# A change to a kernel

A Trainium2 kernel in Tile for eight cores. Each change is traced through the code before it is run; then its result is given, and at the end why.

## The inputs

From the reference program:

~~~python
D_MODEL = 1024
BATCH = 1
SEQ = 256
DEPTH = 1
MOBA_HEAD_DIM = 64
MOBA_HEADS = (D_MODEL // 2) // MOBA_HEAD_DIM
MOBA_WIDTH = MOBA_HEADS * MOBA_HEAD_DIM
MOBA_BLOCK = 256
MOBA_TOPK = 3
Q_BLOCK = 128
GLA_HEADS = 4
GLA_VAL_DIM = (D_MODEL // 2) // GLA_HEADS
GLA_KEY_DIM = GLA_VAL_DIM // 2
GLA_VWIDTH = GLA_HEADS * GLA_VAL_DIM
GLA_KWIDTH = GLA_HEADS * GLA_KEY_DIM
GLA_GATE_RANK = 16
GLA_GATE_TAU = 16.0
GLA_CHUNK = 64
MIX_WIDTH = MOBA_WIDTH + GLA_VWIDTH
IN_COLS = 3 * MOBA_WIDTH + 2 * GLA_KWIDTH + 2 * GLA_VWIDTH + GLA_GATE_RANK
D_FF = 256 * ((8 * D_MODEL // 3 + 255) // 256)
CONV_WIDTH = 3
ROPE_THETA = 10000.0
EPS = 1e-6
kernel_name = "hymba_moba_gla_convglu"
_drawn_inputs = setup_float32
def setup_float32(seed: int = 0) -> dict:
    key = jax.random.key(0)
    ks = jax.random.split(key, 16)
    f32 = jnp.float32
    D, L = D_MODEL, DEPTH
    nrm = lambda k, shape, fan: jax.random.normal(k, shape, f32) * (fan ** -0.5)
    return {
        "x": jax.random.normal(ks[0], (BATCH, SEQ, D), f32),
        "attn_norm_g": 1.0 + 0.02 * jax.random.normal(ks[1], (L, D), f32),
        "w_in": nrm(ks[2], (L, D, IN_COLS), D),
        "w_gate_up": nrm(ks[3], (L, GLA_GATE_RANK, GLA_KWIDTH), GLA_GATE_RANK),
        "b_gate": 0.1 * jax.random.normal(ks[4], (L, GLA_KWIDTH), f32),
        "gla_norm_g": 1.0 + 0.02 * jax.random.normal(ks[5], (L, GLA_HEADS, GLA_VAL_DIM), f32),
        "w_out": nrm(ks[6], (L, MIX_WIDTH, D), MIX_WIDTH),
        "ffn_norm_g": 1.0 + 0.02 * jax.random.normal(ks[7], (L, D), f32),
        "w_ffn_up": nrm(ks[8], (L, D, 2 * D_FF), D),
        "conv_w": nrm(ks[9], (L, CONV_WIDTH, 2 * D_FF), CONV_WIDTH),
        "conv_b": 0.02 * jax.random.normal(ks[10], (L, 2 * D_FF), f32),
        "w_ffn_down": nrm(ks[11], (L, D_FF, D), D_FF),
        "final_norm_g": 1.0 + 0.02 * jax.random.normal(ks[12], (D,), f32),
    }
def setup_float32(seed=0):
    import zlib
    import numpy as np
    out = dict(_drawn_inputs(seed))
    spreads = {}
    factors = {'attn_norm_g': 2.83,
     'b_gate': 3.184,
     'gla_norm_g': 6.462,
     'ffn_norm_g': 4.105,
     'conv_b': 4.192,
     'final_norm_g': 2.892}
    for name, (base, spread) in spreads.items():
        noise = np.random.default_rng([zlib.crc32(name.encode()), seed]).standard_normal(out[name].shape)
        drawn = base * np.exp(spread * noise) if base else spread * noise
        out[name] = __import__('jax').numpy.asarray(drawn.astype(out[name].dtype))
    for name, factor in factors.items():
        out[name] = (out[name] * factor).astype(out[name].dtype)
    return out
def setup_inputs():
    return {k: jnp.asarray(v).astype(jnp.bfloat16) for k, v in setup_float32(0).items()}
~~~

## The kernel

This version passes the check below.

~~~python
import contextlib
import numpy as np
import ml_dtypes
import concourse.bass as bass
from concourse import mybir
BF = mybir.dt.bfloat16
F32 = mybir.dt.float32
AF = mybir.ActivationFunctionType
OP = mybir.AluOpType
AX = mybir.AxisListType
RG = [list(range(8))]
S = 256
EPS = 1e-6
FT = [(0, 128), (128, 128), (256, 96)]
def input_shard_spec():
    ax = ("core_a", "core_b", "hbm")
    return {"w_out": (None, None, ax), "w_ffn_down": (None, ax, None)}
def _consts():
    bf = ml_dtypes.bfloat16
    p = np.arange(128)[:, None]
    pos = np.arange(S, dtype=np.float64)[None, :]
    ang = pos / (10000.0 ** ((p % 32) / 32.0))
    sel = [(4 * (p % 16) + q == np.arange(64)[None, :]).astype(np.float32) for q in range(4)]
    j = np.arange(64)[None, :]
    sel += [((p % 16 == j // 4) & (p // 16 == 2 * (j % 4) + c)).astype(np.float32) for c in range(2)]
    k = np.arange(64)
    blk = np.where(k[:, None] // 4 == k[None, :] // 4, 1.0 / 1024, 0.0).astype(np.float32)
    return (np.concatenate([np.cos(ang), np.sin(ang)], 1).astype(bf),
            np.concatenate(sel, 1).astype(bf), blk)
def kernel(tc, ins, outs):
    nc = tc.nc
    dcs_np, sel_np, blk_np = _consts()
    dcs_d = nc.inline_tensor(dcs_np, name="c_dcs")
    sel_d = nc.inline_tensor(sel_np, name="c_sel")
    blk_d = nc.inline_tensor(blk_np, name="c_blk")
    pe, ve, ac, gp, sy = nc.tensor, nc.vector, nc.scalar, nc.gpsimd, nc.sync
    w_in = ins["w_in"][0].rearrange("(k p) c -> p k c", p=128)
    x_d = ins["x"][0]
    ET = mybir.EngineType
    with tc.sbuf_pool(name="sb", bufs=1) as P, tc.psum_pool(name="ps", bufs=1) as Q, \
            tc.manual_schedule(engines={ET.PE, ET.Activation, ET.DVE, ET.SP, ET.Pool}), contextlib.ExitStack() as stack:
        def sb(shape, dt, name):
            return P.tile(shape, dt, name=name)
        def ps(shape, dt, name, bank):
            return Q.tile(shape, dt, name=name, tag=f"b{bank}")
        xin = [sb([128, 1024], BF, f"x{i}") for i in range(2)]
        prm = sb([8, 128], BF, "prm")
        dcs = sb([128, 512], BF, "dcs")
        wA = sb([128, 8, 16], BF, "wA")
        wB = sb([128, 8, 2, 64], BF, "wB")
        wD = sb([128, 8, 2, 64], BF, "wD")
        wC = sb([128, 8, 4, 64], BF, "wC")
        gup = sb([17, 64], BF, "gup")
        gB = sb([128, 64], BF, "gB")
        sy.dma_start(out=xin[0][:], in_=x_d[0:128, :])
        pid = sy.partition_id()
        gpid = gp.partition_id()
        o64 = pid * 64
        hh = pid // 2
        oth = (hh * 4 + 1 - pid) * 64
        ac.dma_start(out=prm[:], in_=ins["attn_norm_g"][0].rearrange("(k p) -> k p", p=128))
        ac.dma_start(out=xin[1][:], in_=x_d[128:256, :])
        ac.preload_act_table_set("natural_log_exp_and_others")
        sy.dma_start(out=wA[:], in_=w_in[:, :, 3072:3088])
        sy.dma_start(out=wB[:, :, 0, :], in_=w_in[:, :, bass.ds(hh * 64 + 1536, 64)])
        sy.dma_start(out=wB[:, :, 1, :], in_=w_in[:, :, bass.ds(hh * 64 + 1792, 64)])
        sy.dma_start(out=gup[0:16, :], in_=ins["w_gate_up"][0][:, bass.ds(hh * 64, 64)])
        sy.dma_start(out=gup[16:17, :], in_=ins["b_gate"][:, bass.ds(hh * 64, 64)])
        sy.dma_start(out=wD[:, :, 1, :], in_=w_in[:, :, bass.ds(o64 + 512, 64)])
        sy.dma_start(out=dcs[:], in_=dcs_d[:])
        sy.dma_start(out=wD[:, :, 0, :], in_=w_in[:, :, bass.ds(o64, 64)])
        sy.dma_start(out=wC[:, :, 0, :], in_=w_in[:, :, bass.ds(o64 + 2560, 64)])
        sy.dma_start(out=wC[:, :, 1, :], in_=w_in[:, :, bass.ds(o64 + 2048, 64)])
        sy.dma_start(out=wC[:, :, 2, :], in_=w_in[:, :, bass.ds(oth + 2048, 64)])
        sy.dma_start(out=wC[:, :, 3, :], in_=w_in[:, :, bass.ds(o64 + 1024, 64)])
        gcol = sb([128, 1], BF, "gcol")
        sy.dma_start(out=gB[:], in_=ins["gla_norm_g"].rearrange("o h d -> o (h d)")[0, bass.ds(o64, 64)].partition_broadcast(128))
        wO = sb([128, 8, 128], BF, "wO")
        wo_d = ins["w_out"][0].rearrange("(s r q) d -> s q r d", s=2, q=64)
        for s in range(2):
            sy.dma_start(out=wO[s * 64:(s + 1) * 64], in_=wo_d[s])
        sy.dma_start(out=gcol[:], in_=ins["ffn_norm_g"].rearrange("o d -> d o")[bass.ds(pid * 128, 128), :])
        cvr = sb([8, 352], BF, "cvr")
        sy.dma_start(out=cvr[0:6, :], in_=ins["conv_w"][0].rearrange("j (h c) -> (j h) c", h=2)[:, bass.ds(pid * 352, 352)])
        sy.dma_start(out=cvr[6:8, :], in_=ins["conv_b"].rearrange("o (h c) -> (o h) c", h=2)[:, bass.ds(pid * 352, 352)])
        wU = [sb([128, 4, 2, 352], BF, f"wU{k}") for k in range(2)]
        wu_d = ins["w_ffn_up"][0].rearrange("(k p) (h c) -> p k h c", p=128, h=2)
        def load_up(k, h):
            sy.dma_start(out=wU[k][:, :, h, :], in_=wu_d[:, k * 4:k * 4 + 4, h, bass.ds(pid * 352, 352)])
        load_up(0, 0)
        load_up(0, 1)
        load_up(1, 0)
        load_up(1, 1)
        wF = sb([128, 3, 1024], BF, "wF")
        wf_d = ins["w_ffn_down"][0]
        sel = sb([128, 384], BF, "sel")
        blk = sb([64, 64], F32, "blk")
        fg = sb([64, 256], BF, "fg")
        one = sb([128, 128], BF, "one")
        ve.memset(one[:], 1.0)
        wrm = sb([128, 512], BF, "wrm")
        ve.memset(wrm[:], 0.0)
        eps = sb([128, 1], F32, "eps")
        ve.memset(eps[:], EPS)
        inv1k = sb([128, 1], BF, "inv1k")
        ve.memset(inv1k[:], 1.0 / 1024)
        lr = sb([17, 256], BF, "lr")
        ve.memset(lr[:], 1.0)
        c18 = sb([128, 192], BF, "c18")
        ve.memset(c18[:], 0.125)
        ident = sb([128, 128], BF, "ident")
        U = sb([128, 128], BF, "U")
        Bm = sb([128, 128], BF, "Bm")
        Dm = sb([128, 128], BF, "Dm")
        mneg = sb([128, 128], BF, "mneg")
        kh = sb([128, 4, 256], BF, "kh")
        msk = sb([128, 2, 192], BF, "msk")
        hs = [sb([128, 2, 258], BF, f"hs{t}") for t in range(3)]
        xsl = sb([128, 2, 128], BF, "xsl")
        csR = sb([128, 2, 256], F32, "csR")
        R = sb([128, 256], F32, "R")
        gp.affine_select(ident[:], one[:], [[1, 128]], OP.is_equal, 0.0, base=0, channel_multiplier=-1)
        gp.affine_select(U[:], one[:], [[1, 128]], OP.is_ge, 0.0, base=0, channel_multiplier=-1)
        gp.affine_select(Bm[:], one[:], [[32, 4], [0, 32]], OP.is_ge, 0.0, base=15, channel_multiplier=-1)
        gp.tensor_tensor(Dm[:], U[:], Bm[:], OP.subtract)
        gp.affine_select(mneg[:], wrm[:, 0:128], [[-1, 128]], OP.is_ge, 1e30, base=0, channel_multiplier=1)
        for h in range(4):
            ve.memset(kh[:, h], 0.0)
        dup = sb([128, 2, 64], BF, "dup")
        rot = sb([128, 2, 2, 32], BF, "rot")
        gp.affine_select(dup[:], wrm[:, 0:128].rearrange("p (c n) -> p c n", c=2), [[0, 2], [-1, 64]], OP.not_equal, 1.0,
                         base=0, channel_multiplier=1)
        gp.affine_select(dup[:], dup[:], [[0, 2], [-1, 64]], OP.not_equal, 1.0, base=-64, channel_multiplier=1)
        for c in range(2):
            gp.affine_select(rot[:, :, c, :], wrm[:, 0:64].rearrange("p (s n) -> p s n", s=2), [[-64, 2], [-1, 32]],
                             OP.not_equal, (-1.0, 1.0)[c], base=(-32, 0)[c], channel_multiplier=1)
        for r in range(2):
            gp.affine_select(msk[:, r, 0:128], c18[:, 0:128], [[64, 4], [1, 32]], OP.is_ge, 0.0, base=32 * r,
                             channel_multiplier=-1)
            gp.affine_select(msk[:, r, 128:192], c18[:, 0:64], [[64, 2], [1, 32]], OP.is_ge, 0.0, base=32 * r,
                             channel_multiplier=-1)
        for t in range(3):
            gp.memset(hs[t][:, :, 0:2], 0.0)
        def warm(n, bank):
            w = ps([128, 512], F32, f"wm{nc.next_id()}", bank)
            for _ in range(n):
                pe.matmul(w[:], lhsT=wrm[:, 0:128], rhs=wrm[:], start=True, stop=True)
        warm(4, 5)
        ss = sb([128, 2], F32, "ss")
        rs = sb([128, 2], F32, "rs")
        junk = sb([128, 1024], BF, "junk")
        xT = sb([128, 8, 256], BF, "xT")
        gat = sb([128, 8], F32, "gat")
        pg = ps([128, 8], BF, "pg", 7)
        pxT = [[ps([128, 4, 128], BF, f"pxT{i}{b}", ((0, 1), (3, 4))[i][b]) for b in range(2)] for i in range(2)]
        pxU = ps([128, 2, 128], BF, "pxU", 6)
        def tr(i, k):
            pe.transpose(pxU[:, k - 6, :] if i == 1 and k >= 6 else pxT[i][k // 4][:, k % 4, :], xin[i][:, k * 128:(k + 1) * 128], ident[:])
        def ev(i, b):
            ve.tensor_tensor(xT[:, 4 * b:4 * b + 4, i * 128:(i + 1) * 128], pxT[i][b][:],
                             gat[:, 4 * b:4 * b + 4].unsqueeze(2).to_broadcast([128, 4, 128]), OP.mult)
        pe.transpose(pg[:], prm[0:8, :], ident[0:8, 0:8])
        ve.tensor_copy(gat[:], pg[:])
        for i in range(2):
            for k in range(8):
                tr(i, k)
            ac.activation(junk[:], xin[i][:], AF.Square, accum_out=ss[:, i:i + 1])
        ev(0, 0)
        ev(0, 1)
        ev(1, 0)
        ve.tensor_tensor(xT[:, 4:6, 128:256], pxT[1][1][:, 0:2, :],
                         gat[:, 4:6].unsqueeze(2).to_broadcast([128, 2, 128]), OP.mult)
        def evk(k):
            ac.activation(xT[:, k, 128:256], pxU[:, k - 6, :], AF.Copy, scale=gat[:, k:k + 1])
        lms = sb([128, 2], F32, "lms")
        rs16 = sb([128, 2], BF, "rs16")
        nrs = sb([128, 2], F32, "nrs")
        ac.activation(lms[:], ss[:], AF.Ln, bias=eps[:], scale=1.0 / 1024)
        evk(6)
        ac.activation(rs16[:], lms[:], AF.Exp, scale=-0.5)
        evk(7)
        ac.activation(rs[:], lms[:], AF.Exp, scale=-0.5)
        R_p = ps([128, 256], F32, "R_p", 7)
        lz = ps([16, 256], F32, "lz", 2)
        def lzm(i, ks):
            for k in ks:
                pe.matmul(lz[:, i * 128:(i + 1) * 128], lhsT=wA[:, k, :], rhs=xT[:, k, i * 128:(i + 1) * 128],
                          start=(k == 0), stop=(k == 7))
        lzm(0, range(8))
        lzm(1, range(4))
        for i in range(2):
            pe.matmul(R_p[:, i * 128:(i + 1) * 128], lhsT=rs16[:, i:i + 1].to_broadcast([128, 128]), rhs=ident[:], start=True, stop=True)
        lzm(1, range(4, 8))
        ac.copy(R[:], R_p[:])
        ve.tensor_tensor(lr[0:16, :], lz[:], R[0:16, :], OP.mult)
        qk = ps([128, 256], F32, "qk", 4)
        def proj(ks):
            for k in ks:
                pe.matmul(qk[:], lhsT=wD[:, k].rearrange("p s c -> p (s c)"), rhs=xT[:, k, :], start=(k == 0), stop=(k == 7))
        gqk = ps([128, 256], F32, "gqk", 3)
        def gproj(ks):
            for k in ks:
                pe.matmul(gqk[:], lhsT=wB[:, k].rearrange("p s c -> p (s c)"), rhs=xT[:, k, :], start=(k == 0), stop=(k == 7))
        za = sb([128, 2, 64], F32, "za")
        rc = sb([128, 2, 256], BF, "rc")
        q2 = sb([64, 256], BF, "q2")
        kr = sb([64, 256], BF, "kr")
        ls = sb([128, 2, 2, 64], BF, "ls")
        gqs = sb([128, 256], BF, "gqs")
        rf = sb([128, 4], F32, "rf")
        qx = sb([128, 256], BF, "qx")
        kx = sb([128, 4, 256], BF, "kx")
        qh = sb([128, 256], BF, "qh")
        mx = sb([128, 2], F32, "mx")
        sm = sb([128, 2], F32, "sm")
        pr = sb([128, 384], BF, "pr")
        vn = sb([128, 2, 192], BF, "vn")
        ex = sb([128, 2, 64], F32, "ex")
        gs = sb([128, 2, 64], F32, "gs")
        AT = sb([128, 6, 2, 32], BF, "AT")
        ATf = AT[:].rearrange("p j r t -> p (j r t)")
        osq = sb([128, 2, 128], BF, "osq")
        ors = sb([128, 2], F32, "ors")
        yn = sb([128, 2, 128], BF, "yn")
        yT = sb([128, 256], BF, "yT")
        pt = sb([128, 384], BF, "pt")
        hv = [slice(i * 128, (i + 1) * 128) for i in range(2)]
        Y = sb([128, 8, 256], BF, "Y")
        X1 = sb([128, 8, 256], BF, "X1")
        SSs = [sb([128, 8], F32, f"SS{i}") for i in range(2)]
        xr = sb([128, 2, 128], BF, "xr")
        drs = [sb([128, 1024], BF, f"drecv{a}") for a in range(2)]
        FGs = [sb([64, 8, 256], BF, f"FG{a}") for a in range(2)]
        cc = stack.enter_context(tc.collective(
            replica_groups=RG, shared_outs=[t[:] for t in (Y, X1, *SSs, xr, *drs, *FGs)], sems=18))
        gproj(range(5))
        zn = ps([128, 2, 64], F32, "zn", 7)
        for i in range(2):
            pe.matmul(zn[:, i, :], lhsT=lr[:, i * 128:(i + 1) * 128], rhs=gup[:], start=True, stop=True)
        gproj(range(5, 8))
        ve.tensor_tensor(csR[:, 0], dcs[:, 0:256], R[:], OP.mult)
        gp.tensor_tensor(csR[:, 1], dcs[:, 256:512], R[:], OP.mult)
        ac.activation(za[:], zn[:], AF.Abs)
        ac.activation(za[:], za[:], AF.Exp, scale=-1.0)
        ac.activation(za[:], za[:], AF.Ln, bias=1.0)
        ve.tensor_tensor(gqs[:], gqk[:], R[:], OP.mult)
        ve.tensor_scalar(nrs[:], rs[:], -1.0, None, OP.mult)
        ve.tensor_scalar(lms[:], lms[:], -0.5, None, OP.mult)
        proj(range(5))
        gd = [ps([128, 256], F32, f"gd{s}", (0, 6)[s]) for s in range(2)]
        for s in (0, 1):
            hs_ = slice(64 * s, 64 * s + 64)
            pe.matmul(gd[s][:], lhsT=dup[hs_].rearrange("p c n -> p (c n)"), rhs=gqs[hs_, :], start=True, stop=True)
        proj(range(5, 8))
        gds = [sb([128, 256], BF, f"gds{s}") for s in range(2)]
        for s in (0, 1):
            ac.copy(gds[s][:], gd[s][:])
        for i in range(2):
            ve.scalar_tensor_tensor(ls[:, i], zn[:, i].unsqueeze(1).to_broadcast([128, 2, 64]), 0.0,
                                    za[:, i].unsqueeze(1).to_broadcast([128, 2, 64]), OP.min, OP.subtract)
        for c in range(2):
            ve.tensor_tensor(rc[:, c], qk[:], csR[:, c], OP.mult)
        G = ps([128, 2, 256], F32, "G", 1)
        l0, l1 = [ls[:, i].rearrange("p c d -> p (c d)") for i in range(2)]
        pe.matmul(G[:, 0, 0:128], lhsT=l0, rhs=U[:], start=True, stop=True)
        pe.matmul(G[:, 0, 128:256], lhsT=l0, rhs=one[:], start=True, stop=False)
        pe.matmul(G[:, 0, 128:256], lhsT=l1, rhs=U[:], start=False, stop=True)
        pe.matmul(G[:, 1, 0:128], lhsT=l0, rhs=Dm[:], start=True, stop=True)
        pe.matmul(G[:, 1, 128:256], lhsT=l1, rhs=Dm[:], start=True, stop=True)
        r_p = ps([128, 2, 64], F32, "r_p", 7)
        for i in range(2):
            for k in range(8):
                pe.matmul(r_p[:, i], lhsT=xT[:, k, i * 128:(i + 1) * 128], rhs=wC[:, k, 0, :], start=(k == 0), stop=(k == 7))
        qkr = [ps([64, 256], F32, f"qkr{s}", (2, 5)[s]) for s in range(2)]
        for c in range(2):
            for s in (1, 0):
                pe.matmul(qkr[s][:], lhsT=ident[:, 64 * s:64 * s + 64] if c == 0 else rot[:, s].rearrange("p a n -> p (a n)"),
                          rhs=rc[:, c], start=(c == 0), stop=(c == 1))
        G4 = G[:, 0].rearrange("p (j r t) -> p j r t", j=4, r=2)
        for r in range(2):
            lo = slice(64 * r, 64 * r + 64)
            ac.activation(rf[lo, :], G4[lo, :, r, 15], AF.Copy, scale=1.0 / 16)
        ac.activation(qx[:], G[:, 1], AF.Exp, scale=1.0 / 16)
        def kexp(j):
            n = 64 * (j + 1)
            ac.activation(kx[:, j, 0:n], G[:, 0, 0:n], AF.Exp, bias=rf[:, j:j + 1], scale=-1.0 / 16)
        def khat(j):
            n = 64 * (j + 1)
            ve.tensor_tensor(kh[:, j, 0:n], gds[1][:, 0:n], kx[:, j, 0:n], OP.mult)
        sc = [ps([128, 128 * (i + 1)], F32, f"sc{i}", (4, 2)[i])[:] for i in range(2)]
        def smax(i):
            ve.tensor_reduce(mx[:, i:i + 1], sc[i][:], AX.X, OP.min)
        def sexp(i):
            ac.activation(pr[:, 128 * i:128 * (2 * i + 1)], sc[i][:], AF.Exp, bias=mx[:, i:i + 1], scale=-1.0,
                          accum_out=sm[:, i:i + 1])
        v_p = [ps([128, 192], F32, f"v_p{i}", (3, 5)[i]) for i in range(2)]
        def vproj(i, ks=range(8)):
            for k in ks:
                pe.matmul(v_p[i][:], lhsT=xT[:, k, i * 128:(i + 1) * 128],
                          rhs=wC[:, k].rearrange("p s c -> p (s c)")[:, 64:256], start=(k == 0), stop=(k == 7))
        pA = [ps([128, 192], F32, f"pA{r}", (0, 6)[r]) for r in range(2)]
        def gscore(jc):
            for j, c in jc:
                for r in range(2):
                    lo = slice(64 * r, 64 * r + 64)
                    b = 2 * j + r
                    pe.matmul(pA[r][:, c * 32:(c + 1) * 32], lhsT=kh[lo, j, 128 * (c // 4):128 * (c // 4) + 128],
                              rhs=qh[lo, b * 32:(b + 1) * 32], start=True, stop=True)
        def amask(c0, c1):
            for r in range(2):
                ve.tensor_tensor(AT[:, c0:c1, r, :], pA[r][:, c0 * 32:c1 * 32].rearrange("p (j t) -> p j t", t=32),
                                 msk[:, r, c0 * 32:c1 * 32].rearrange("p (j t) -> p j t", t=32), OP.mult)
        def gateexp(i):
            ac.activation(ex[:, i], r_p[:, i], AF.Exp, scale=nrs[:, i:i + 1])
        def vals(i, c0, c1):
            ve.tensor_tensor(vn[:, i, c0:c1], v_p[i][:, c0:c1], rs[:, i:i + 1].to_broadcast([128, c1 - c0]), OP.mult)
        oy = [ps([128, (192, 128)[i]], F32, f"oy{i}", (1, 7)[i]) for i in range(2)]
        def osquare(i):
            ac.activation(osq[:, i], oy[i][:, 0:128], AF.Square, accum_out=ors[:, i:i + 1])
        def ors_ln(i):
            ac.activation(ors[:, i:i + 1], ors[:, i:i + 1], AF.Ln, bias=eps[:], scale=1.0 / 128)
        def ors_exp(i):
            ac.activation(ors[:, i:i + 1], ors[:, i:i + 1], AF.Exp, bias=lms[:, i:i + 1], scale=-0.5)
        def ynat(i):
            ve.scalar_tensor_tensor(yn[:, i, 64:128], oy[i][:, 0:64], ors[:, i:i + 1], gs[:, i], OP.mult, OP.mult)
        def ymoba(i):
            ve.tensor_tensor(yn[:, i, 0:64], oy[i][:, 128:192], sm[:, i:i + 1].to_broadcast([128, 64]), OP.mult)
        kexp(0)
        kexp(1)
        ve.tensor_tensor(qh[:], gds[0][:], qx[:], OP.mult)
        khat(0)
        khat(1)
        kexp(2)
        ac.copy(kr[:], qkr[1][:])
        ve.tensor_scalar(q2[:], qkr[0][:], -0.125, None, OP.mult)
        khat(2)
        kexp(3)
        vproj(0, range(2))
        gscore(((0, 0), (1, 1)))
        vproj(0, range(2, 4))
        amask(0, 2)
        khat(3)
        gateexp(0)
        gateexp(1)
        pe.matmul(sc[0], lhsT=ident[:], rhs=mneg[:], start=True, stop=False)
        pe.matmul(sc[1][:, 128:256], lhsT=ident[:], rhs=mneg[:], start=True, stop=False)
        pe.matmul(sc[0], lhsT=q2[:, 0:128], rhs=kr[:, 0:128], start=False, stop=True)
        pe.matmul(sc[1][:, 128:256], lhsT=q2[:, 128:256], rhs=kr[:, 128:256], start=False, stop=True)
        pe.matmul(sc[1][:, 0:128], lhsT=q2[:, 128:256], rhs=kr[:, 0:128], start=True, stop=True)
        vproj(0, range(4, 8))
        smax(0)
        smax(1)
        ac.activation(ex[:], ex[:], AF.Ln, bias=1.0)
        gscore(((2, 2), (2, 4), (3, 3), (3, 5)))
        sexp(0)
        vals(0, 0, 192)
        ac.activation(ex[:], ex[:], AF.Exp, scale=-1.0)
        sexp(1)
        amask(2, 6)
        ve.tensor_tensor(gs[:], r_p[:], gB[:].unsqueeze(1).to_broadcast([128, 2, 64]), OP.mult)
        vproj(1, range(3))
        pe.matmul(oy[0][:, 0:128], lhsT=ATf[:, 0:128], rhs=vn[:, 0, 0:128], start=True, stop=True)
        pt_p = ps([128, 128], BF, "pt_p", 4)
        pe.transpose(pt_p[:], pr[:, 0:128], ident[:])
        vproj(1, range(3, 8))
        osquare(0)
        ors_ln(0)
        ors_exp(0)
        ve.tensor_copy(pt[:, 0:128], pt_p[:])
        ve.reciprocal(sm[:, 0:1], sm[:, 0:1])
        for i in range(2):
            gp.tensor_copy(xsl[:, i, :], xin[i][:, bass.ds(gpid * 128, 128)])
        gp.tensor_tensor(gs[:], gs[:], ex[:], OP.mult)
        pe.matmul(oy[0][:, 128:192], lhsT=pt[:, 0:128], rhs=vn[:, 0, 128:192], start=True, stop=True)
        pt_q = ps([128, 256], BF, "pt_q", 2)
        for b in (1, 2):
            pe.transpose(pt_q[:, (b - 1) * 128:b * 128], pr[:, b * 128:(b + 1) * 128], ident[:])
        ve.reciprocal(sm[:, 1:2], sm[:, 1:2])
        vals(1, 0, 128)
        vals(1, 128, 192)
        pe.matmul(oy[1][:], lhsT=ATf[:, 128:256], rhs=vn[:, 0, 0:128], start=True, stop=False)
        pe.matmul(oy[1][:], lhsT=ATf[:, 256:384], rhs=vn[:, 1, 0:128], start=False, stop=True)
        ve.tensor_tensor(yn[:, 0, 0:64], oy[0][:, 128:192], sm[:, 0:1].to_broadcast([128, 64]), OP.mult)
        ynat(0)
        ve.tensor_copy(pt[:, 128:384], pt_q[:])
        yTp = ps([128, 256], BF, "yTp", 6)
        qv = [slice(q * 64, (q + 1) * 64) for q in range(4)]
        x1p = [ps([128, 64], F32, f"x1p{q}", (5, 1, 3)[q]) for q in range(3)]
        pe.transpose(yTp[:, hv[0]], yn[:, 0], ident[:])
        om1 = ps([128, 64], F32, "om1", 0)
        pe.matmul(om1[:], lhsT=pt[:, 128:256], rhs=vn[:, 0, 128:192], start=True, stop=False)
        pe.matmul(om1[:], lhsT=pt[:, 256:384], rhs=vn[:, 1, 128:192], start=False, stop=True)
        osquare(1)
        ors_ln(1)
        ors_exp(1)
        ve.tensor_copy(yT[:, hv[0]], yTp[:, hv[0]])
        ve.tensor_tensor(yn[:, 1, 0:64], om1[:], sm[:, 1:2].to_broadcast([128, 64]), OP.mult)
        ynat(1)
        warm(2, 2)
        for q in range(3):
            pe.matmul(x1p[q][:], lhsT=xsl[:, q // 2, :], rhs=ident[:, qv[q % 2]], start=True, stop=False)
        pe.transpose(yTp[:, hv[1]], yn[:, 1], ident[:])
        ve.tensor_copy(yT[:, hv[1]], yTp[:, hv[1]])
        ac.preload_act_table_set("abs_reciprocal_sqrt_and_small")
        gcf = sb([128, 1], F32, "gcf")
        def send(i, out, in_, **kw):
            n = cc.remote_dma_broadcast_einops(out, in_, remote_sem=cc.sems[i], **kw)
            cc.wait_inc(cc.sems[i], n, acquire=[out])
        for q in range(4):
            send((0, 9, 16, 17)[q], Y[:, :, qv[q]], yT[:, qv[q]], repeat="R p f -> S p R f")
        ve.tensor_copy(gcf[:], gcol[:])
        x1g = sb([128, 256], BF, "x1g")
        sqs = sb([128, 256], BF, "sqs")
        x1o = sb([128, 2, 8, 16], BF, "x1o")
        x1n = sb([128, 2, 128], BF, "x1n")
        ssp = ps([128, 2], F32, "ssp", 4)
        sso = [sb([128, 1], F32, f"sso{i}") for i in range(2)]
        def rowsq(i):
            pe.matmul(ssp[:, i:i + 1], lhsT=sqs[:, hv[i]], rhs=inv1k[:], start=True, stop=True)
            ve.tensor_copy(sso[i][:], ssp[:, i:i + 1])
        def outproj(q):
            for r in range(8):
                pe.matmul(x1p[q][:], lhsT=wO[:, r, :], rhs=Y[:, r, qv[q]], start=False, stop=(r == 7))
        def x1out(q):
            ve.tensor_tensor(x1g[:, qv[q]], x1p[q][:], gcf[:].to_broadcast([128, 64]), OP.mult)
            ac.activation(sqs[:, qv[q]], x1p[q][:], AF.Square)
        def x1own(q):
            ac.copy(x1o[:, :, 2 * q:2 * q + 2, :], x1p[q][:].rearrange("p (s a t) -> p a s t", a=2, t=16))
        for q in range(2):
            outproj(q)
            x1out(q)
        x1p.append(ps([128, 64], F32, "x1p3", 6))
        pe.matmul(x1p[3][:], lhsT=xsl[:, 1, :], rhs=ident[:, qv[1]], start=True, stop=False)
        cvT = sb([128, 3, 8], F32, "cvT")
        cvp = ps([128, 3, 8], BF, "cvp", 7)
        for t, (c0, cn) in enumerate(FT):
            pe.transpose(cvp[0:cn, t, :], cvr[:, c0:c0 + cn], ident[0:8, 0:8])
        ve.tensor_copy(cvT[:, 0:2, :], cvp[:, 0:2, :])
        ve.tensor_copy(cvT[0:96, 2, :], cvp[0:96, 2, :])
        def cv(t, j, h):
            cn = FT[t][1]
            return cvT[0:cn, t, j * 2 + h:j * 2 + h + 1]
        dg = sb([96, 2, 3, 96], BF, "dg")
        dg1 = sb([128, 3, 128], BF, "dg1")
        warm(1, 2)
        outproj(2)
        x1out(2)
        rowsq(0)
        outproj(3)
        x1out(3)
        for q in range(4):
            x1own(q)
        for i, sl in ((1, slice(0, 64)), (10, slice(64, 128)), (3, None), (2, hv[1])):
            if sl is None:
                send(i, SSs[0][:].unsqueeze(2), sso[0][:], repeat="R p f -> S p R f")
            else:
                send(i, X1[:, :, sl], x1g[:, sl], repeat="R p f -> S p R f")
        hT = [sb([128, 256], BF, f"hT{t}") for t in range(3)]
        hps = [[ps([128, 2, 128], F32, f"hp{t}{b}", (t, 6 - t)[b]) for b in range(2)] for t in range(2)]
        hp2 = [ps([128, 256], F32, f"hp2{h}", (2, 0)[h]) for h in range(2)]
        def hreg(t, h, lo, n):
            cn = FT[t][1]
            return hp2[h][0:cn, lo:lo + n] if t == 2 else hps[t][lo // 128][:, h, lo % 128:lo % 128 + n]
        def up(t, lo, n, hs_=(0, 1), ks=range(8)):
            c0, cn = FT[t]
            for h in hs_:
                for k in ks:
                    pe.matmul(hreg(t, h, lo, n), lhsT=wU[k // 4][:, k % 4, h, c0:c0 + cn], rhs=X1[:, k, lo:lo + n],
                              start=(k == 0), stop=(k == 7))
        up(0, 0, 64)
        up(0, 64, 64, (0,))
        rowsq(1)
        up(0, 64, 64, (1,))
        tot = [sb([128, 1], F32, f"tot{i}") for i in range(2)]
        def rsum(i):
            ve.tensor_reduce(tot[i][:], SSs[i][:], AX.X, OP.add)
        rsum(0)
        for j in range(3):
            ve.tensor_scalar(dg1[:, j, :], ident[:], cv(1, j, 0), None, OP.mult)
        for h in range(1):
            for j in range(3):
                ve.tensor_scalar(dg[:, h, j, :], ident[0:96, 0:96], cv(2, j, h), None, OP.mult)
        send(12, SSs[1][:].unsqueeze(2), sso[1][:], repeat="R p f -> S p R f")
        xnp = ps([128, 2, 128], BF, "xnp", 3)
        for a in range(2):
            pe.transpose(xnp[:, a, :], x1o[:, a].rearrange("p s t -> p (s t)"), ident[:])
        tot16 = [sb([128, 1], BF, f"tot16{i}") for i in range(2)]
        rbp = ps([128, 256], F32, "rbp", 7)
        rb = sb([128, 256], F32, "rb")
        def rstd(i):
            ac.activation(tot16[i][:], tot[i][:], AF.Abs_reciprocal_sqrt, bias=eps[:])
        def rbc(i):
            pe.matmul(rbp[:, hv[i]], lhsT=tot16[i][:].to_broadcast([128, 128]), rhs=ident[:], start=True, stop=True)
            ve.tensor_copy(rb[:, hv[i]], rbp[:, hv[i]])
        def scale(t, hs_, lo, n):
            cn = FT[t][1]
            if t == 2:
                ve.tensor_tensor(hs[t][0:cn, hs_, 2:258], hreg(t, hs_, 0, 256), rb[0:cn, :], OP.mult)
                return
            ve.tensor_tensor(hs[t][0:cn, hs_, 2 + lo:2 + lo + n], hreg(t, hs_, lo, n),
                             rb[0:cn, lo:lo + n].unsqueeze(1).to_broadcast([cn, 2, n]), OP.mult)
        gts = [sb([128, 256], BF, f"gt{t}") for t in range(3)]
        def silu(t, g, vbias):
            cn = FT[t][1]
            ac.activation(gts[t][0:cn, :], g, AF.Silu, bias=cv(t, 3, 0) if vbias else 0.0)
        def gate(t, v):
            cn = FT[t][1]
            v4, g4 = [y.rearrange("p (s a t) -> p s a t", a=2, t=16) for y in (v, gts[t][0:cn, :])]
            o4 = hT[t][0:cn, :].rearrange("p (a s t) -> p s a t", a=2, t=16)
            if t < 2:
                ve.tensor_tensor(o4, v4, g4, OP.mult)
            else:
                for a in range(2):
                    ve.scalar_tensor_tensor(o4[:, :, a, :], v4[:, :, a, :], cv(t, 3, 1), g4[:, :, a, :], OP.add, OP.mult)
        cw = [sb([128, 3, 256], BF, f"cw{t}") for t in range(2)]
        cg = sb([128, 256], BF, "cg")
        cg1 = sb([128, 128], BF, "cg1")
        cp = sb([128, 2, 128], BF, "cp")
        def taps(t, js=(2, 1, 0)):
            for j in js:
                f, b = (AF.Identity, cv(t, 3, 1)) if j == 2 else (AF.Copy, 0.0)
                ac.activation(cw[t][:, j, :], hs[t][:, 1, j:j + 256], f, bias=b, scale=cv(t, j, 1))
        def tapsum(t, js=(1, 0)):
            for j in js:
                ve.tensor_tensor(cw[t][:, 2, :], cw[t][:, 2, :], cw[t][:, j, :], OP.add)
        def gtap(j):
            if j == 2:
                ve.tensor_scalar(cg[:], hs[0][:, 0, 2:258], cv(0, 2, 0), cv(0, 3, 0), OP.mult, OP.add)
            else:
                ve.scalar_tensor_tensor(cg[:], hs[0][:, 0, j:j + 256], cv(0, j, 0), cg[:], OP.mult, OP.add)
        both = slice(0, 2)
        rstd(0)
        up(1, 0, 128, (0,), range(4))
        rsum(1)
        up(1, 0, 128, (0,), range(4, 7))
        rbc(0)
        rstd(1)
        up(1, 0, 128, (0,), range(7, 8))
        scale(0, both, 0, 128)
        up(1, 0, 128, (1,))
        ac.copy(x1n[:], xnp[:])
        send(4, xr[:], x1n[:], rearrange="R (S t) a d -> S (R t) a d", sizes=dict(t=16))
        ve.memset(wF[0:1, :, 0:1], 0.0)
        for t, (c0, cn) in enumerate(FT):
            sy.dma_start(out=wF[0:cn, t, :], in_=wf_d[c0:c0 + cn, :])
        sy.dma_start(out=sel[:], in_=sel_d[:])
        sy.dma_start(out=blk[:], in_=blk_d[:])
        sy.dma_start(out=fg[:], in_=ins["final_norm_g"].rearrange("(q j) -> q j", q=4).partition_broadcast(16))
        ac.preload_act_table_set("silu_and_others")
        for h in range(1, 2):
            for j in range(3):
                ve.tensor_scalar(dg[:, h, j, :], ident[0:96, 0:96], cv(2, j, h), None, OP.mult)
        up(0, 128, 128, (0,), range(4))
        rbc(1)
        up(0, 128, 128, (0,), range(4, 8))
        up(0, 128, 128, (1,))
        scale(1, both, 0, 128)
        gp.tensor_scalar(cg1[:], hs[1][:, 0, 2:130], cv(1, 2, 0), cv(1, 3, 0), OP.mult, OP.add)
        for j in (1, 0):
            gp.tensor_scalar(cp[:, j, :], hs[1][:, 0, j:j + 128], cv(1, j, 0), None, OP.mult)
            gp.tensor_tensor(cg1[:], cg1[:], cp[:, j, :], OP.add)
        scale(0, both, 128, 128)
        gtap(2)
        taps(0)
        up(1, 128, 128)
        gtap(1)
        scale(1, both, 128, 128)
        gtap(0)
        up(2, 0, 256)
        taps(1, (2,))
        silu(0, cg[:], False)
        taps(1, (1, 0))
        tapsum(0, (1,))
        scale(2, 0, 0, 256)
        tapsum(0, (0,))
        gate(0, cw[0][:, 2, :])
        hc1 = ps([128, 128], F32, "hc1", 7)
        for j in range(3):
            pe.matmul(hc1[:], lhsT=dg1[:, j, :], rhs=hs[1][:, 0, 128 + j:256 + j], start=(j == 0), stop=(j == 2))
        ac.activation(gts[1][:, 0:128], cg1[:], AF.Silu)
        ac.activation(gts[1][:, 128:256], hc1[:], AF.Silu, bias=cv(1, 3, 0))
        scale(2, 1, 0, 256)
        tapsum(1)
        gate(1, cw[1][:, 2, :])
        hc2 = [ps([96, 256], F32, f"hc2{h}", 1 + h) for h in range(2)]
        def conv_pe(h):
            for j in range(3):
                pe.matmul(hc2[h][:], lhsT=dg[:, h, j, :], rhs=hs[2][0:96, h, j:j + 256], start=(j == 0), stop=(j == 2))
        dps = [[[None, None], [None, None]], [[None, None], [None, None]]]
        DB = (((3, 4), (5, 6)), ((0, 7), (1, 2)))
        def down(t, a, hs_=(0, 1)):
            cn = FT[t][1]
            for h in hs_:
                for e in range(2):
                    if t == 0:
                        dps[a][h][e] = ps([128, 256], F32, f"dp{a}{h}{e}", DB[a][h][e])
                    pe.matmul(dps[a][h][e][:], lhsT=hT[t][0:cn, a * 128:(a + 1) * 128],
                              rhs=wF[0:cn, t, h * 512 + e * 256:h * 512 + e * 256 + 256], start=(t == 0), stop=(t == 2))
        conv_pe(0)
        down(0, 0)
        conv_pe(1)
        down(0, 1, (0,))
        silu(2, hc2[0][:], True)
        ac.preload_act_table_set("abs_reciprocal_sqrt_and_small")
        gate(2, hc2[1][:])
        for t, a, h in ((1, 0, 0), (1, 0, 1), (1, 1, 0), (2, 0, 0), (2, 0, 1), (2, 1, 0), (0, 1, 1), (1, 1, 1), (2, 1, 1)):
            down(t, a, (h,))
        od = outs[0][0].rearrange("(s a t) (q j) -> a (t q) s j", s=8, a=2, q=4)
        for a in range(2):
            ds_ = sb([128, 1024], BF, f"dsend{a}")
            for h in range(2):
                ve.tensor_copy(ds_[:, h * 512:h * 512 + 256], dps[a][h][0][:])
                ac.copy(ds_[:, h * 512 + 256:h * 512 + 512], dps[a][h][1][:])
                hs_ = slice(h * 512, h * 512 + 512)
                send(((5, 14), (6, 13))[a][h], drs[a][:, hs_], ds_[:, hs_], rearrange="R (S t) d -> S (R t) d", sizes=dict(t=16))
        fin = [ps([64, 256], F32, f"fin{a}", (3, 5)[a]) for a in range(2)]
        def resid(a):
            for c in range(2):
                pe.matmul(fin[a][:, c * 128:(c + 1) * 128], lhsT=sel[:, 256 + c * 64:320 + c * 64], rhs=xr[:, a, :],
                          start=(c == 0), stop=False)
        resid(0)
        fs = [sb([64, 1], F32, f"fs{a}") for a in range(2)]
        fr = [sb([64, 1], F32, f"fr{a}") for a in range(2)]
        ft = [ps([64, 1], F32, f"ft{a}", (4, 6)[a]) for a in range(2)]
        fj = [sb([64, 256], BF, f"fj{a}") for a in range(2)]
        fo = [sb([64, 256], BF, f"fo{a}") for a in range(2)]
        fw = [sb([64, 256], BF, f"fw{a}") for a in range(2)]
        def fsum(a, qs):
            for q in qs:
                pe.matmul(fin[a][:], lhsT=sel[:, q * 64:(q + 1) * 64], rhs=drs[a][:, q * 256:(q + 1) * 256], start=False, stop=(q == 3))
        def fsq(a):
            ac.activation(fj[a][:], fin[a][:], AF.Square, accum_out=fs[a][:])
        def fmean(a):
            pe.matmul(ft[a][:], lhsT=blk[:], rhs=fs[a][:], start=True, stop=True)
        def frstd(a):
            ac.activation(fr[a][:], ft[a][:], AF.Abs_reciprocal_sqrt, bias=eps[0:64])
        fsum(0, range(2))
        resid(1)
        fsum(0, range(2, 4))
        fsq(0)
        ve.tensor_tensor(fw[0][:], fin[0][:], fg[:], OP.mult)
        fsum(1, range(2))
        fmean(0)
        fsum(1, range(2, 4))
        frstd(0)
        ve.tensor_scalar(fo[0][:], fw[0][:], fr[0][:], None, OP.mult)
        fsq(1)
        ve.tensor_tensor(fw[1][:], fin[1][:], fg[:], OP.mult)
        fmean(1)
        frstd(1)
        ve.tensor_scalar(fo[1][:], fw[1][:], fr[1][:], None, OP.mult)
        for a, i, p0, p1, q in ((0, 7, 0, 32, sy), (0, 15, 32, 64, ac), (1, 8, 0, 32, sy), (1, 11, 32, 64, ac)):
            send(i, FGs[a][p0:p1], fo[a][p0:p1], repeat="R p f -> S p R f")
            q.dma_start(out=od[a, p0:p1], in_=FGs[a][p0:p1])
~~~

## The check

Each version is built for the chip and then run in the instruction-level simulator with its race detector on. The run must end, and the outputs must be finite and agree with the reference within bounds. A version can fail by a data race, a semaphore race, a deadlock, NaN or inf, wrong values, a read of memory that it has not written, or a refusal by the build. The simulator fills memory that was never written with NaN and refuses most reads of bytes that still belong to an earlier tile. Tile gives a tile its slot at its first write; tiles of one tag take their slots in the order in which the code first writes them, while other ready work may be reordered; a deadlock over slots is found when the kernel is built.

## Change 1, to the kernel above

~~~diff
--- before.py
+++ after.py
@@ -50,7 +50,8 @@
         wB = sb([128, 8, 2, 64], BF, "wB")
         wD = sb([128, 8, 2, 64], BF, "wD")
         wC = sb([128, 8, 4, 64], BF, "wC")
-        gup = sb([17, 64], BF, "gup")
+        gup = sb([128, 64], BF, "gup")
+        bB = sb([128, 64], BF, "bB")
         gB = sb([128, 64], BF, "gB")
         sy.dma_start(out=xin[0][:], in_=x_d[0:128, :])
         pid = sy.partition_id()
@@ -62,10 +63,10 @@
         ac.dma_start(out=xin[1][:], in_=x_d[128:256, :])
         ac.preload_act_table_set("natural_log_exp_and_others")
         sy.dma_start(out=wA[:], in_=w_in[:, :, 3072:3088])
+        sy.dma_start(out=gup[:], in_=ins["w_gate_up"][0][:, bass.ds(hh * 64, 64)].unsqueeze(0).to_broadcast([8, 16, 64]))
         sy.dma_start(out=wB[:, :, 0, :], in_=w_in[:, :, bass.ds(hh * 64 + 1536, 64)])
         sy.dma_start(out=wB[:, :, 1, :], in_=w_in[:, :, bass.ds(hh * 64 + 1792, 64)])
-        sy.dma_start(out=gup[0:16, :], in_=ins["w_gate_up"][0][:, bass.ds(hh * 64, 64)])
-        sy.dma_start(out=gup[16:17, :], in_=ins["b_gate"][:, bass.ds(hh * 64, 64)])
+        sy.dma_start(out=bB[:], in_=ins["b_gate"][0, bass.ds(hh * 64, 64)].partition_broadcast(128))
         sy.dma_start(out=wD[:, :, 1, :], in_=w_in[:, :, bass.ds(o64 + 512, 64)])
         sy.dma_start(out=dcs[:], in_=dcs_d[:])
         sy.dma_start(out=wD[:, :, 0, :], in_=w_in[:, :, bass.ds(o64, 64)])
@@ -104,8 +105,12 @@
         ve.memset(eps[:], EPS)
         inv1k = sb([128, 1], BF, "inv1k")
         ve.memset(inv1k[:], 1.0 / 1024)
-        lr = sb([17, 256], BF, "lr")
-        ve.memset(lr[:], 1.0)
+        m2 = sb([128, 2], F32, "m2")
+        bd = sb([128, 2, 64], BF, "bd")
+        wAT = sb([128, 128], BF, "wAT")
+        wG = sb([128, 8, 64], BF, "wG")
+        irs = sb([128, 2], F32, "irs")
+        dr = sb([128, 2, 128], BF, "dr")
         c18 = sb([128, 192], BF, "c18")
         ve.memset(c18[:], 0.125)
         ident = sb([128, 128], BF, "ident")
@@ -153,46 +158,44 @@
         gat = sb([128, 8], F32, "gat")
         pg = ps([128, 8], BF, "pg", 7)
         pxT = [[ps([128, 4, 128], BF, f"pxT{i}{b}", ((0, 1), (3, 4))[i][b]) for b in range(2)] for i in range(2)]
-        pxU = ps([128, 2, 128], BF, "pxU", 6)
-        def tr(i, k):
-            pe.transpose(pxU[:, k - 6, :] if i == 1 and k >= 6 else pxT[i][k // 4][:, k % 4, :], xin[i][:, k * 128:(k + 1) * 128], ident[:])
-        def ev(i, b):
-            ve.tensor_tensor(xT[:, 4 * b:4 * b + 4, i * 128:(i + 1) * 128], pxT[i][b][:],
-                             gat[:, 4 * b:4 * b + 4].unsqueeze(2).to_broadcast([128, 4, 128]), OP.mult)
+        def ev(i, k0, k1):
+            ve.tensor_tensor(xT[:, k0:k1, i * 128:(i + 1) * 128], pxT[i][k0 // 4][:, k0 % 4:k0 % 4 + k1 - k0, :],
+                             gat[:, k0:k1].unsqueeze(2).to_broadcast([128, k1 - k0, 128]), OP.mult)
+        ve.tensor_reduce(m2[:], ident[:].rearrange("p (m e r) -> p e m r", m=4, e=2), AX.XY, OP.add)
+        gp.tensor_tensor(bd[:], gup[:].unsqueeze(1).to_broadcast([128, 2, 64]), m2[:].unsqueeze(2).to_broadcast([128, 2, 64]), OP.mult)
         pe.transpose(pg[:], prm[0:8, :], ident[0:8, 0:8])
         ve.tensor_copy(gat[:], pg[:])
+        wap = ps([128, 128], BF, "wap", 6)
         for i in range(2):
             for k in range(8):
-                tr(i, k)
+                pe.transpose(pxT[i][k // 4][:, k % 4, :], xin[i][:, k * 128:(k + 1) * 128], ident[:])
+                if (i, k) == (1, 3):
+                    pe.transpose(wap[:], wA[:].rearrange("p k r -> p (k r)"), ident[:])
             ac.activation(junk[:], xin[i][:], AF.Square, accum_out=ss[:, i:i + 1])
-        ev(0, 0)
-        ev(0, 1)
-        ev(1, 0)
-        ve.tensor_tensor(xT[:, 4:6, 128:256], pxT[1][1][:, 0:2, :],
-                         gat[:, 4:6].unsqueeze(2).to_broadcast([128, 2, 128]), OP.mult)
-        def evk(k):
-            ac.activation(xT[:, k, 128:256], pxU[:, k - 6, :], AF.Copy, scale=gat[:, k:k + 1])
+        ev(0, 0, 4)
+        ev(0, 4, 6)
+        ve.tensor_copy(wAT[:], wap[:])
+        ev(0, 6, 8)
+        ev(1, 0, 4)
+        ev(1, 4, 8)
+        wGp = ps([128, 4, 2, 64], F32, "wGp", 2)
+        for m in range(4):
+            g = slice(32 * m, 32 * m + 32)
+            pe.matmul(wGp[:, m].rearrange("p e c -> p (e c)"), lhsT=wAT[g, :], rhs=bd[g].rearrange("p e c -> p (e c)"), start=True, stop=True)
         lms = sb([128, 2], F32, "lms")
         rs16 = sb([128, 2], BF, "rs16")
         nrs = sb([128, 2], F32, "nrs")
         ac.activation(lms[:], ss[:], AF.Ln, bias=eps[:], scale=1.0 / 1024)
-        evk(6)
         ac.activation(rs16[:], lms[:], AF.Exp, scale=-0.5)
-        evk(7)
+        ac.copy(wG[:], wGp[:].rearrange("p m e c -> p (m e) c"))
+        ac.activation(irs[:], lms[:], AF.Exp, scale=0.5)
         ac.activation(rs[:], lms[:], AF.Exp, scale=-0.5)
         R_p = ps([128, 256], F32, "R_p", 7)
-        lz = ps([16, 256], F32, "lz", 2)
-        def lzm(i, ks):
-            for k in ks:
-                pe.matmul(lz[:, i * 128:(i + 1) * 128], lhsT=wA[:, k, :], rhs=xT[:, k, i * 128:(i + 1) * 128],
-                          start=(k == 0), stop=(k == 7))
-        lzm(0, range(8))
-        lzm(1, range(4))
         for i in range(2):
             pe.matmul(R_p[:, i * 128:(i + 1) * 128], lhsT=rs16[:, i:i + 1].to_broadcast([128, 128]), rhs=ident[:], start=True, stop=True)
-        lzm(1, range(4, 8))
         ac.copy(R[:], R_p[:])
-        ve.tensor_tensor(lr[0:16, :], lz[:], R[0:16, :], OP.mult)
+        for i in range(2):
+            gp.tensor_scalar(dr[:, i, :], ident[:], irs[:, i:i + 1], None, OP.mult)
         qk = ps([128, 256], F32, "qk", 4)
         def proj(ks):
             for k in ks:
@@ -233,14 +236,22 @@
         FGs = [sb([64, 8, 256], BF, f"FG{a}") for a in range(2)]
         cc = stack.enter_context(tc.collective(
             replica_groups=RG, shared_outs=[t[:] for t in (Y, X1, *SSs, xr, *drs, *FGs)], sems=18))
-        gproj(range(5))
-        zn = ps([128, 2, 64], F32, "zn", 7)
-        for i in range(2):
-            pe.matmul(zn[:, i, :], lhsT=lr[:, i * 128:(i + 1) * 128], rhs=gup[:], start=True, stop=True)
-        gproj(range(5, 8))
+        zn = ps([128, 2, 64], F32, "zn", 0)
+        zm = sb([128, 2, 64], F32, "zm")
+        def zproj(i, ks):
+            for k in ks:
+                pe.matmul(zn[:, i, :], lhsT=xT[:, k, i * 128:(i + 1) * 128], rhs=wG[:, k, :], start=(k == 0), stop=False)
+        gproj(range(2))
+        zproj(0, range(8))
+        pe.matmul(zn[:, 0, :], lhsT=dr[:, 0, :], rhs=bB[:], start=False, stop=True)
+        zproj(1, range(8))
+        pe.matmul(zn[:, 1, :], lhsT=dr[:, 1, :], rhs=bB[:], start=False, stop=True)
+        gproj(range(2, 8))
         ve.tensor_tensor(csR[:, 0], dcs[:, 0:256], R[:], OP.mult)
         gp.tensor_tensor(csR[:, 1], dcs[:, 256:512], R[:], OP.mult)
-        ac.activation(za[:], zn[:], AF.Abs)
+        for i in range(2):
+            ac.activation(za[:, i], zn[:, i], AF.Abs, scale=rs[:, i:i + 1])
+            ve.tensor_scalar(zm[:, i], zn[:, i], 0.0, rs[:, i:i + 1], OP.min, OP.mult)
         ac.activation(za[:], za[:], AF.Exp, scale=-1.0)
         ac.activation(za[:], za[:], AF.Ln, bias=1.0)
         ve.tensor_tensor(gqs[:], gqk[:], R[:], OP.mult)
@@ -256,8 +267,8 @@
         for s in (0, 1):
             ac.copy(gds[s][:], gd[s][:])
         for i in range(2):
-            ve.scalar_tensor_tensor(ls[:, i], zn[:, i].unsqueeze(1).to_broadcast([128, 2, 64]), 0.0,
-                                    za[:, i].unsqueeze(1).to_broadcast([128, 2, 64]), OP.min, OP.subtract)
+            ve.tensor_tensor(ls[:, i], zm[:, i].unsqueeze(1).to_broadcast([128, 2, 64]),
+                             za[:, i].unsqueeze(1).to_broadcast([128, 2, 64]), OP.subtract)
         for c in range(2):
             ve.tensor_tensor(rc[:, c], qk[:], csR[:, c], OP.mult)
         G = ps([128, 2, 256], F32, "G", 1)
~~~

### Trace

1. The diff, hunk by hunk.
 - Tiles: `gup` grows from [17, 64] to [128, 64], and `bB` [128, 64] is new.
 - Loads: `gup` is loaded once from a [8, 16, 64] broadcast view. `bB` is loaded by `partition_broadcast(128)`. The bias row of the old `gup` goes.
 - Tiles again: `lr` and its memset go. `m2`, `bd`, `wAT`, `wG`, `irs` and `dr` come.
 - Transposes: `pxU` (bank 6) and `evk` go, so `pxT[1][1]` (bank 4) holds k = 4..7. `wap` takes bank 6, and `wGp` [128, 4, 2, 64] fp32 takes bank 2 in place of `lz`. Four matmuls over `wAT[g, :]` and `bd[g]` fill it. `wG`, `irs` and `dr` follow.
 - Gate: `zn` moves from bank 7 to bank 0 and is made by `zproj` plus a bias matmul. `zm` is new.
 - `ls` reads `zm` and `za` instead of `zn` and `za`.

2. Does the `gup` load put the right row on each partition? The view repeats 16 rows eight times, so partition p gets row p % 16. Source [8, 16, 64] and destination [128, 64] have 8192 elements each. The `fg` line has the same form: [16, 4, 256] into [64, 256]. The repeat is on the source, and the Trainium skill's DMA page allows a source to repeat. The leading count of 8 limits the number of DMA engines, which is only speed. `bB` has the form of `gB`. Each is written whole before its first reader.

3. What do `m2` and `bd` hold? In `"p (m e r) -> p e m r"` with m=4, e=2, r is 16. The XY sum leaves [128, 2], with `m2[p, e]` = 1 where (p // 16) % 2 = e. For p = 0 this is (1, 0), for p = 16 (0, 1), for p = 127 (0, 1). The output is fp32. `bd` is `gup` times that on GpSimd, all operands in SBUF. `ident` comes from GpSimd earlier, and `m2` from VectorE is a tracked dependency. Values are sound.

4. What does `wAT` hold? `wA` viewed as [128, 128] has column k*16 + r; its transpose puts that index on the partition. Partitions 32m..32m+31 therefore hold k = 2m and k = 2m+1. Multiplying by `bd[g]` gives, for e = 0, the r-sum for k = 2m, and for e = 1 that for k = 2m+1. At m = 0 this gives k = 0, 1; at m = 2, k = 4, 5; at m = 3, k = 6, 7. The copy `"p m e c -> p (m e) c"` files them in that order. `wap` is bf16 with an even unit-step output, as the transpose needs.

5. The four matmuls as TensorE runs them:
 `pe.matmul(wGp[:, m]..., lhsT=wAT[g, :], rhs=bd[g]..., start=True, stop=True)` with `g = slice(32 * m, 32 * m + 32)`.
 Operands start at partitions 0, 32, 64 and 96 with K = 32 and M = 128. The Trainium skill's TensorE page allows these starts, and says the row position follows from the SBUF start partition. They are thus four different row tiles of one tiling mode.
 Output bytes per partition: `wGp` is 4 * 2 * 64 * 4 = 2048 bytes, exactly one bank. m = 0 writes bytes 0..511, m = 1 writes 512..1023, m = 2 writes 1024..1535, m = 3 writes 1536..2047. All cover 128 partitions, so all four quadrants of bank 2.

6. Does anything keep those four apart in time? They are consecutive on the PE queue, with nothing between them. Different columns do not help: the Trainium skill's PSUM page says two TensorE writes from different row tiles of one tiling mode into one bank and quadrant raise a collision, at four or more fp32 columns per matmul, and that software must synchronise them. Here each writes 128 columns. The TensorE page describes matmuls in distinct row groups as running concurrently, starting about 4 ns apart.
 Could the automatic dependencies close it? Two instructions on TensorE get queue order only, and that is documented as enough except across row tiles, where each row tile needs its own PSUM tile. All four share the tile `wGp` and no semaphore stands between them. The suspicion stands: a PSUM bank conflict.

7. Is that pattern present and tolerated in the unchanged lines? The half-array matmuls are `gd[s]`, rows 0..63 and 64..127, in banks `(0, 6)[s]`, and `gscore`, whose r = 0 and r = 1 go to `pA[r]` in banks `(0, 6)[r]`. Each row tile has its own bank. The short transposes from `prm[0:8]` and `cvr` all start at partition 0. So the unchanged code gives no example of two row tiles in one PSUM tile; the new loop is the first.

8. Does the `has_written` state add a fault? Every `start=True` clears the bank's bits, but each of the four is a whole group. Nothing accumulates later in `wGp`, so this closes. In `zn`, group 0 ends with `stop=True` at `dr[:, 0, :]` before `zproj(1, ...)` starts, so clearing its bits loses nothing.

9. Slots. Tag b0: `pxT[0][0]`, `zn`, `gd[0]`, `pA[0]`, in that order. `zn` is last read by `Abs` and `zm`, both written before the `gd` matmuls, and neither needs `gd`. Tag b6: `wap`, `gd[1]`; `wap` is freed by the `wAT` copy. Tag b2: `wGp`, `qkr[0]`; `wGp` is freed by `ac.copy(wG[:], ...)`. Tag b4: `pxT[1][1]`, then `qk` after `ev(1, 4, 8)`. No cycle appears.

10. Arithmetic of the gate. `irs` = exp(0.5 * ln) is the inverse of `rs`. `dr` is a diagonal with `irs`, so the bias term is `irs` times `bB`, and the later scale `rs` cancels it. `zm` = min(zn, 0) * rs with rs > 0, and `za` takes |zn * rs|. `ls` = zm - za then matches the old min(z, 0) - ln(1 + exp(-|z|)). `wG` and `dr` round to bf16, a small relative change.

11. Engine neighbours. GpSimd touches only SBUF in `bd` and `dr`. ScalarE and VectorE both read `zn` in bank 0; different engines on one bank are serialised by the dependency tracker, and the same holds for TensorE's writes there. `irs` is written on ScalarE before `dr` reads it.

12. Weighing. The values, slots and operand forms close. The one remaining fault is in the `wGp` loop: four row tiles write one bank back to back with only queue order, on every schedule, since `wGp` is one bank and the four stand together. It is met early, before any output exists. The forecast is a conflict on PSUM bank 2 reported as a race.

Verdict before the run: it fails with a data race (chance of passing: 8 in 100).

### Result

The version failed with a data race.

~~~text
concourse.bass_interp.WorkerRaceCondition: Worker process crashed during simulation: 1 (exit code 1), 2 (exit code 1), 3 (exit code 1), 4 (exit code 1), 5 (exit code 1), 6 (exit code 1), 7 (exit code 1), 8 (exit code 1)
Worker 1 raised bass_rust.PsumBankConflict: PSUM bank conflict (core 0): PE WRITE(wGp_259) and the earlier PE WRITE(wGp_259) both use PSUM bank 7, partitions 0-31, and nothing orders them: the earlier instruction is PE instruction #46 and engine PE is only synchronized with PE instructions through #36. PSUM collision: two Tensor Engine matmuls from different row tiles (stationary operands at SBUF partitions 0 and 32, tiling mode 32x128) write the same PSUM bank quadrant (partitions 0-127 and 0-127) without ordering. The PE array runs different row tiles of one tiling mode concurrently; on trn2 [cut]
Prior Instruction I-260 :  PE Matmult wait:S[Pool_88]>=17 out=[dt.float32@wGp_259_set:[[512, 128], [1, 128]]] in=[dt.bfloat16@bd_161_set:[[128, 32], [1, 128]], dt.bfloat16@wAT_162_set:[[128, 32], [1, 128]]] start_tensor_calc=True stop_tensor_calc=True tile_size=(32, 128) tile_position=(0, 0) ldweights=False  layer=timed_kernel
Current Instruction I-261 :  PE Matmult out=[dt.float32@wGp_259_set+128:[[512, 128], [1, 128]]] in=[dt.bfloat16@bd_161_set+4096:[[128, 32], [1, 128]], dt.bfloat16@wAT_162_set+4096:[[128, 32], [1, 128]]] start_tensor_calc=True stop_tensor_calc=True tile_size=(32, 128) tile_position=(32, 0) ldweights=False  layer=timed_kernel
Prior Instruction Traceback:
File "kernel.py", line 184, in kernel
pe.matmul(wGp[:, m].rearrange("p e c -> p (e c)"), lhsT=wAT[g, :], rhs=bd[g].rearrange("p e c -> p (e c)"), start=True, stop=True)
~~~

## Trying a fix

Steps 5 and 6 found it: the m = 0 matmul, PE instruction #46, and the m = 1 matmul at partition 32 both write `wGp`, reported as bank 7, with PE ordered only through #36. One row tile can fill the bank: masking `bd` per k permits one K = 128 matmul.

~~~diff
--- before.py
+++ after.py
@@ -106,6 +106,6 @@
         inv1k = sb([128, 1], BF, "inv1k")
         ve.memset(inv1k[:], 1.0 / 1024)
-        m2 = sb([128, 2], F32, "m2")
-        bd = sb([128, 2, 64], BF, "bd")
+        m8 = sb([128, 8], F32, "m8")
+        bd = sb([128, 8, 64], BF, "bd")
         wAT = sb([128, 128], BF, "wAT")
         wG = sb([128, 8, 64], BF, "wG")
@@ -162,6 +162,6 @@
             ve.tensor_tensor(xT[:, k0:k1, i * 128:(i + 1) * 128], pxT[i][k0 // 4][:, k0 % 4:k0 % 4 + k1 - k0, :],
                              gat[:, k0:k1].unsqueeze(2).to_broadcast([128, k1 - k0, 128]), OP.mult)
-        ve.tensor_reduce(m2[:], ident[:].rearrange("p (m e r) -> p e m r", m=4, e=2), AX.XY, OP.add)
-        gp.tensor_tensor(bd[:], gup[:].unsqueeze(1).to_broadcast([128, 2, 64]), m2[:].unsqueeze(2).to_broadcast([128, 2, 64]), OP.mult)
+        ve.tensor_reduce(m8[:], ident[:].rearrange("p (k r) -> p k r", k=8), AX.X, OP.add)
+        gp.tensor_tensor(bd[:], gup[:].unsqueeze(1).to_broadcast([128, 8, 64]), m8[:].unsqueeze(2).to_broadcast([128, 8, 64]), OP.mult)
         pe.transpose(pg[:], prm[0:8, :], ident[0:8, 0:8])
         ve.tensor_copy(gat[:], pg[:])
@@ -179,8 +179,6 @@
         ev(1, 0, 4)
         ev(1, 4, 8)
-        wGp = ps([128, 4, 2, 64], F32, "wGp", 2)
-        for m in range(4):
-            g = slice(32 * m, 32 * m + 32)
-            pe.matmul(wGp[:, m].rearrange("p e c -> p (e c)"), lhsT=wAT[g, :], rhs=bd[g].rearrange("p e c -> p (e c)"), start=True, stop=True)
+        wGp = ps([128, 8, 64], F32, "wGp", 2)
+        pe.matmul(wGp[:].rearrange("p k c -> p (k c)"), lhsT=wAT[:], rhs=bd[:].rearrange("p k c -> p (k c)"), start=True, stop=True)
         lms = sb([128, 2], F32, "lms")
         rs16 = sb([128, 2], BF, "rs16")
@@ -188,5 +186,5 @@
         ac.activation(lms[:], ss[:], AF.Ln, bias=eps[:], scale=1.0 / 1024)
         ac.activation(rs16[:], lms[:], AF.Exp, scale=-0.5)
-        ac.copy(wG[:], wGp[:].rearrange("p m e c -> p (m e) c"))
+        ac.copy(wG[:], wGp[:])
         ac.activation(irs[:], lms[:], AF.Exp, scale=0.5)
         ac.activation(rs[:], lms[:], AF.Exp, scale=-0.5)
~~~

`m8[p, k]` is 1 only where p // 16 = k, so column block k sums exactly the 16 ranks of that k. One matmul of 512 fp32 columns fills one bank from one row tile, which removes the pair. `bd` grows by 768 bytes per partition, and the slots keep their order. The remaining risk is a fault hidden later, in the `zn` accumulation, the broadcast operands or the bf16 rounding of the bias diagonal; the trace shows none. Chance of passing: 88 in 100.

The patched version passed the check.

The patched version passes, so the run confirms in the simulator both the repair and the lines of the change that it keeps; it was not run on a chip. The patch cures the fault: only one matmul, in one row tile, fills `wGp`, with no order added. It multiplies mostly by zeros and widens `bd` to eight column blocks. The printed code shows no second place to mend.

## Why change 1 failed

Different row tiles of one tiling mode may not write one PSUM bank and quadrant at the same time, and software must order them. The Trainium skill's PSUM page gives the rule. Before the change `lzm` read all 128 partitions of `wA` and `xT`, a single row tile in `lz`. The fault is one of the chip too: the page measured error 1004 at four or more fp32 columns per matmul, and these write 128.

The trace in hindsight. The forecast before the run was right, and step 6 decided it, on the row starts and the one-bank size from step 5. Step 12 says "a conflict on PSUM bank 2"; the message says bank 7, since the 2 in the code is only the tag `b2`, not a physical bank. Step 5 has the same slip in "all four quadrants of bank 2", and steps 1, 7, 9 and 11 name tags or banks by the same numbers; that two tags never share a bank while tiles of both live is all that the argument needs.

Step 7's list of partial-array matmuls is short: the score matmuls over `q2` and `kr` and those of `fmean` contract over 64 rows, and those of `conv_pe` and of `down` at t = 2 over 96, but all start at partition 0, as do the other matmuls into the tiles they write, so none of them puts two row tiles in one PSUM tile.

Step 9's finding of no cycle was borne out by the first run already: a deadlock over slots is found when the kernel is built, and that version reached the simulator.

The patched version keeps the `gup` and `bB` loads and the `wAT`, `dr`, `zn` and `zm` lines, and its pass supports steps 2, 10 and 11, what step 8 says of `zn`, and the layout of `wAT` in step 4. It replaces `m2`, the two-wide `bd` and the four groups in `wGp`, so what step 3 and the rest of steps 4 and 8 work out for them stays untested.

To carry over. To carry over: when a change splits a matmul's contraction into slices of one tiling mode that start at different SBUF partitions, check that each row tile writes a PSUM tile of its own, or that a wait or an explicit drain orders their writes to a shared bank and quadrant; disjoint columns of one bank and queue order on TensorE do not separate them.
